# Transformer layer with dilated attention, gated convolution and MLP, with caches

A Trainium2 kernel in raw Bass for eight cores, and a series of changes to it. Each change is traced through the code, then its result is given.

`make_plan` writes one list, `STEPS`, which every engine walks in the same order, taking the kinds that are its own. In the first phase SP loads `x` tiles, the tiles are normalised, transposed into `xnT` and projected through PSUM banks 0 and 1, and attention chunks run through S, M, PV and O steps spread between the projections. Scores use `pp[1]` and `pp[2]`, PV results use banks 6 and 7, and the numerators with their sums go to `NZ` in DRAM. A second phase attends for the sample tokens over the caches, and a third combines the results and runs the output projection and the MLP. All order between engines and DMAs comes from explicit counting semaphores, with the class `Waits` leaving out any wait that the engine has already made.

## The inputs

The reference program's inputs, by name, type and shape, before any split over the cores:

~~~text
x_prompt: float32 [8, 8192, 1024]
x_sample: float32 [128, 8, 1024]
cache_kv_w128: float32 [1, 128, 128, 2, 4, 64]
cache_kv_w512: float32 [1, 128, 512, 2, 4, 64]
cache_kv_w2048: float32 [1, 128, 2048, 2, 4, 64]
state_conv: float32 [1, 128, 2, 256]
norm_attn_g: float32 [1, 1024]
w_in: float32 [1, 1024, 3072]
conv_w: float32 [1, 3, 256]
w_out: float32 [1, 1024, 1024]
norm_mlp_g: float32 [1, 1024]
w_up: float32 [1, 1024, 4096]
w_down: float32 [1, 4096, 1024]
norm_final_g: float32 [1024]
~~~

## The kernel

This version passes the check below. Parts that the changes do not touch are left out, as marked.

~~~python
import numpy as np
from contextlib import ExitStack
import concourse.bass as bass
import concourse.mybir as mybir
from concourse.bass_utils import run_bass_kernel_spmd
F32 = mybir.dt.float32
BF16 = mybir.dt.bfloat16
AF = mybir.ActivationFunctionType
ALU = mybir.AluOpType
NCORES = 8
D = 1024
SEQ = 8192
NSB = 16
NTS = 128
NTOK = SEQ + NTS
EPS = 1e-6
DIL = (1, 4, 16)
VW = 66
WIN = (128, 512, 2048)
NCLS = (1, 4, 8)
MOFF = (0, 1, 5)
class Mem:
    def __init__(self, nc, base=16384, limit=16384 + 212800):
        self.nc, self.off, self.limit = nc, base, limit
        self.n = 0
        self.offs = {}
    def alloc(self, name, shape, dt, at=None):
        nb = int(np.prod(shape[1:])) * (4 if dt == F32 else 2)
        nb = (nb + 63) // 64 * 64
        off = self.off if at is None else at
        t = self.nc.alloc_sbuf_tensor_at("%s_%d" % (name, self.n), list(shape), dt, offset=off)
        self.offs[name] = off
        self.n += 1
        if at is None:
            self.off += nb
            assert self.off <= self.limit, (name, self.off)
        return t
class Waits:
    def __init__(self, e):
        self.e = e
        self.got = {}
    def wait_ge(self, sem, v):
        if v > self.got.get(sem.name, 0):
            self.e.wait_ge(sem, v)
            self.got[sem.name] = v
class Plan:
    def __init__(self):
        self.steps = []
        self.nring = 0
        self.nproj = 0
        self.nev = {"act": 0, "dve": 0}
        self.alt = 0
        self.free = []
        self.nxb = 0
        self.nkv = 0
        self.slot = 0
        self.due = {}
    def add(self, kind, **kw):
        self.steps.append((kind, kw))
    def later(self, slots, kind, **kw):
        self.due.setdefault(self.slot + slots, []).append((kind, kw))
    def proj(self, kind, eng, copies=1, **kw):
        if eng is None:
            eng = ("act", "dve")[self.alt % 2]
            self.alt += 1
        first = self.nev[eng] + 1
        self.nev[eng] += copies
        self.free.append((eng, self.nev[eng]))
        self.steps.append(("proj", dict(kw, kind=kind, n=self.nring, full=self.nproj + 1, eng=eng, first=first,
                                             act=self.nev["act"])))
        self.nring += 1
        self.nproj += 1
    def xb(self, k):
        self.steps.append(("xb", dict(k=k, n=self.nring)))
        self.free.append(("xT", k + 1))
        self.nring += 1
        self.nxb += 1
    def evacs(self):
        return dict(act=self.nev["act"], dve=self.nev["dve"])
def make_plan():
    P = Plan()
    buf_pv = [0, 0, 0]
    buf_halo = [0, 0, 0]
    nhalo = [0, 0]
    held = 2
    def x_tile(k):
        P.add("xc", k=k)
        if k + 4 < 65:
            P.later(2, "xl", k=k + 4)
        P.later(1, "xb", k=k)
    def run_due(kinds):
        rest = []
        for kind, kw in P.due.get(P.slot, []):
            if kind not in kinds:
                rest.append((kind, kw))
            elif kind == "xb":
                P.xb(kw["k"])
            else:
                P.add(kind, **kw)
        P.due[P.slot] = rest
    def block(tiles, chunks, xs):
        ns = len(tiles)
        at = {}
        for i, a in enumerate(chunks):
            at.setdefault(i * (ns - 1) // len(chunks), []).append(a)
        for i, tile in enumerate(tiles):
            run_due(("M",))
            kind, eng, kw = tile
            P.proj(kind, eng, **kw)
            run_due(("PV",))
            for a in at.get(i, ()):
                P.add("S", **a)
                P.later(1, "M", **a)
                P.later(2, "PV", **a)
                P.later(3, "O", **a)
                if a["last"] and a["g"] < 2 and a["st"] < 3:
                    P.later(2, "halo", **a)
            if kind in ("convH", "sconvH"):
                P.later(1, "cv", **kw)
            run_due(("O", "cv", "halo", "xb", "xl"))
            for k in xs.get(i, ()):
                x_tile(k)
            P.slot += 1
    def spread(first, last, start, stop):
        out = {}
        n = max(1, last - first)
        for i in range(last - first):
            out.setdefault(start + i * (stop - start) // n, []).append(first + i)
        return out
    for k in range(4):
        P.add("xl", k=k)
    for k in range(4):
        P.add("xc", k=k)
        P.add("xl", k=k + 4)
        P.xb(k)
    xs_conv = spread(4, 16, 0, 14)
    chunks = []
    for st in range(4):
        tiles = []
        for ct in range(4):
            for cc in range(2):
                for what in ("B", "C", "H"):
                    tiles.append(("conv" + what, "dve" if what == "H" else "act",
                                  dict(ct=ct, cc=cc, k=4 * st + ct, xb=16 * st + 4 * ct + 4)))
        block(tiles, chunks, xs_conv)
        chunks = []
        if st == 2:
            P.add("consts")
        free = [b for b in range(3) if b != held]
        for g in range(3):
            n = 3 * st + g
            d = DIL[g]
            nblk = 16 // d
            kb = free[0] if g != 1 else free[1]
            guard = dict(pv=max(buf_pv[kb], 16 * (n - 1)), halo=buf_halo[kb])
            common = dict(g=g, st=st, kb=kb, qb=n % 2, xb=16 * st + 16, guard=guard)
            tiles = []
            for r in range(8):
                pair = [2 * r, 2 * r + 1]
                tail = [c for c in pair if st == 3 and (g == 2 or c % nblk == nblk - 1)]
                if not tail:
                    tiles.append(("v", None, dict(common, cs=pair)))
                for c in pair if tail else ():
# ... lines 164 to 166 left out
                    else:
                        tiles.append(("v", None, dict(common, cs=[c])))
            nv = len(tiles)
            for ct in range(4):
                for t in range(2):
                    for p in range(2):
                        tiles.append(("qk", None, dict(common, t=t, p=p, ct=ct)))
            xs = {}
            if g == 2:
                xs = spread(16 * (st + 1), 16 * (st + 1) + 7, nv + 4, nv + 16) if st < 3 else {nv + 4: [64]}
                xs_conv = spread(16 * (st + 1) + 7, 16 * (st + 1) + 16, 0, 16)
            block(tiles, chunks, xs)
            chunks = []
            for c in range(16):
                rho, j = c // nblk, c % nblk
                chunks.append(dict(a=16 * n + c, st=st, g=g, c=c, rho=rho, j=j, kb=kb, qb=n % 2, held=held,
                                   prev=not (st == 0 and j == 0), ev=P.evacs(), last=c == 15,
                                   halo=sum(nhalo) if st else 0))
            if g < 2:
                nhalo[g] += st < 3
                buf_pv[kb], buf_halo[kb] = 16 * (n + 1), sum(nhalo)
            else:
# ... lines 189 to 210 left out
def build_nc():
    nc = bass.Bass("TRN2", target_bir_lowering=False)
    dr = lambda n, s, k: nc.dram_tensor(n, list(s), F32, kind=k).ap()
# ... lines 214 to 231 left out
    NZ = dr("NZ", [NTOK, 780], "Internal")
    cvT = nc.dram_tensor("cvT", [256, NTOK], BF16, kind="Internal").ap()
    mem = Mem(nc)
    pp = [nc.alloc_psum_tensor("pp%d" % i, [128, 1024], F32) for i in range(4)]
    def bank(k):
        return pp[k // 2][:, (k % 2) * 512:(k % 2 + 1) * 512]
    def bank_bf(k):
        return bank(k).bitcast(BF16)
# ... lines 240 to 255 left out
    NPT = 3
    PT = [mem.alloc("PT%d" % i, [128, 2, 2, 256], BF16) for i in range(NPT)]
# ... lines 258 to 276 left out
    NKB, NVC, NTE, NPF = 3, 4, 3, 4
# ... lines 278 to 297 left out
    NHR = 4
    hr = [memB.alloc("hr%d" % i, [128, 256], BF16) for i in range(NHR)]
    NH = 8
# ... lines 301 to 307 left out
    def spair(k):
        return pp[1 + k][:, :].rearrange("p (b x) -> p b x", b=2)
    P = make_plan()
    STEPS, FREE = P.steps, P.free
# ... lines 312 to 317 left out
    NSU = len(sunits)
    ACC = (0, 1, 6)
    psA = [bank(ACC[g])[:, 0:260].rearrange("p (h e) -> p h e", h=4) for g in range(3)]
    psD = [pp[1], pp[2]]
    B_M, B_T = 6, 7
    NT_B = 33
    def nsub(T):
        return 2 if T < 32 else 1
    def nsubs_before(T):
        return 2 * T
    with ExitStack() as es:
        sem = lambda n: es.enter_context(nc.semaphore(n))
# ... lines 330 to 367 left out
        def heads(a):
            g, c, rho = a["g"], a["c"], a["rho"]
            if a["j"]:
                return (lambda rows, p: Kc[a["kb"]][rows, p, (c - 1) * 128:c * 128],
                        lambda h: Vc[a["kb"]][:, c - 1, h, 0:65])
            if g == 2:
                return (lambda rows, p: Kc[a["held"]][rows, p, c * 128:(c + 1) * 128],
                        lambda h: Vc[a["held"]][:, c, h, 0:65])
            return (lambda rows, p: KTh[g][rows, p, rho * 128:(rho + 1) * 128],
                    lambda h: Vh[g][:, rho, h, 0:65])
        def tensor_a(e, W):
            W.wait_ge(s_cdve, 1)
            for kind, a in STEPS:
                if kind == "xb":
                    k, n = a["k"], a["n"]
                    psx = bank_bf(n % 2).rearrange("p (k t) -> p k t", k=8)
                    W.wait_ge(s_xn, k + 1)
                    if n >= 2:
                        eng, v = FREE[n - 2]
# ... lines 387 to 390 left out
                elif kind == "proj":
                    n, what = a["n"], a["kind"]
                    b = bank(n % 2)
                    if n >= 2:
                        eng, v = FREE[n - 2]
                        W.wait_ge(s_free[eng], v)
                    W.wait_ge(s_xnT, a["xb"])
                    if what[-1] in "BCH":
                        W.wait_ge(s_ldw[0], 16)
                    else:
                        W.wait_ge(s_ldw[1 + a["g"]], 48)
                    if what in ("v", "kvt"):
                        d = DIL[a["g"]]
                        nblk = 16 // d
                        for i, c in enumerate(a["cs"] if what == "v" else [a["c"]]):
                            rho, j = c // nblk, c % nblk
                            for kc in range(8):
                                toks = xnT[:, kc, :].rearrange("p (m r) -> p r m", r=d)[:, rho, j * 128:(j + 1) * 128]
                                if what == "v":
                                    col = 1536 + a["g"] * 256
                                    ins = e.matmul(b[:, i * 256:(i + 1) * 256], lhsT=toks, rhs=w_in_sb[:, kc, col:col + 256],
                                                   start=kc == 0, stop=kc == 7)
                                else:
                                    kv = w_in_sb[:, kc, 768:2304].rearrange("p (t c) -> p t c", t=2)
                                    ins = e.matmul(b.rearrange("p (t c) -> p t c", t=2), lhsT=toks,
                                                   rhs=kv[:, :, a["g"] * 256:(a["g"] + 1) * 256], start=kc == 0, stop=kc == 7)
                    elif what == "skv":
                        for t in range(2):
                            col = (1 + t) * 768 + a["g"] * 256
                            for kc in range(8):
                                ins = e.matmul(b[:, t * 256:(t + 1) * 256], lhsT=xnT[:, kc, 0:128],
                                               rhs=w_in_sb[:, kc, col:col + 256], start=kc == 0, stop=kc == 7)
                    else:
                        if what in ("qk", "sq"):
                            col = a["t"] * 768 + a["g"] * 256 + a["p"] * 128
                        else:
                            col = 2304 + "BCH".index(what[-1]) * 256 + a["cc"] * 128
                        tok0, ntok = (0, 128) if what[0] == "s" else (a["ct"] * 512, 512)
                        for kc in range(8):
# ... lines 430 to 432 left out
                elif kind == "S":
# ... lines 434 to 439 left out
                    W.wait_ge(s_free["dve"], a["ev"]["dve"])
                    W.wait_ge(s_hk, a["halo"])
                    for p in range(2):
                        if a["prev"]:
# ... lines 444 to 452 left out
                elif kind == "PV":
                    k, c = a["a"], a["c"]
                    _, vprev = heads(a)
                    W.wait_ge(s_mask, k + 1)
                    W.wait_ge(s_hv, a["halo"])
                    if k >= 2:
                        W.wait_ge(s_o, k - 1)
                    po = bank(6 + k % 2)[:, 0:260].rearrange("p (h e) -> p h e", h=4)
                    for h in range(4):
# ... lines 462 to 464 left out
                        ins = e.matmul(po[:, h, :], lhsT=PT[k % NPT][:, hh, p, 128:256], rhs=Vc[a["kb"]][:, c, h, 0:65],
                                       start=not a["prev"], stop=True)
                    ins.then_inc(s_pv, 1)
        def tensor_s(e, W):
            W.wait_ge(s_free["act"], P.nev["act"])
# ... lines 470 to 533 left out
        SLOTS = {1: [("LN", 2), ("LC", 1), ("E", -1, 0)], 3: [("E", -1, 1)], 5: [("y", -1, 0), ("a", 1, 0)],
# ... lines 535 to 553 left out
        ORDER_B = order_b()
        def tensor_b(e, W):
# ... lines 556 to 558 left out
            for kind, T, i, *half in ORDER_B:
# ... lines 560 to 588 left out
                elif kind == "up":
                    N = nsub(T) * 128
# ... lines 591 to 610 left out
        def evac(e, eng, out_ap, in_ap):
            if eng == "act":
                return e.activation(out=out_ap, in_=in_ap, func=AF.Copy)
            return e.tensor_copy(out=out_ap, in_=in_ap)
        def copy_out(e, W, eng, a):
# ... lines 616 to 618 left out
            if what in ("qk", "v", "kvt"):
                W.wait_ge(s_pv, a["guard"]["pv"])
                W.wait_ge(s_hk, a["guard"]["halo"])
                W.wait_ge(s_hv, a["guard"]["halo"])
            if what == "qk":
                d = DIL[a["g"]]
# ... lines 625 to 645 left out
        def scalar_a(e, W):
            W.wait_ge(s_init, 1)
            for kind, a in STEPS:
                if kind == "xc":
                    k = a["k"]
                    W.wait_ge(s_ldx[k % 4], 16 * (k // 4 + 1))
                    if k >= 2:
                        W.wait_ge(s_xT, k - 1)
# ... lines 654 to 659 left out
                    W.wait_ge(s_norm, 2 * k + 2)
                    e.activation(out=rstd[k % 2][:], in_=rstd[k % 2][:], func=AF.Exp, scale=-0.5).then_inc(s_rstd, 1)
                elif kind == "proj" and a["eng"] == "act":
                    n, what = a["n"], a["kind"]
# ... lines 664 to 673 left out
                    N = 128 if what[0] == "s" else 512
                    e.activation(out=dest[:, 0:N], in_=bank(n % 2)[:, 0:N], func=AF.Copy).then_inc(s_free["act"], 1)
                elif kind == "S":
                    k = a["a"]
                    W.wait_ge(s_s, k + 1)
                    if k >= NPT:
                        W.wait_ge(s_pv, k - NPT + 1)
                    ps = spair(k % 2)
                    if a["prev"]:
                        e.activation(out=PT[k % NPT][:].rearrange("p b q x -> p (b q x)"),
                                     in_=ps.rearrange("p b x -> p (b x)"), func=AF.Exp, scale=0.125).then_inc(s_exp, 1)
                    else:
                        e.activation(out=PT[k % NPT][:].rearrange("p b q x -> p (b q) x")[:, :, 128:256],
                                     in_=ps.rearrange("p b (q x) -> p (b q) x", q=2)[:, :, 128:256], func=AF.Exp,
                                     scale=0.125).then_inc(s_exp, 1)
                elif kind == "halo":
                    g, d = a["g"], DIL[a["g"]]
                    W.wait_ge(s_pv, a["a"] + 1)
                    e.activation(out=Vh[g][:].rearrange("p r h e -> p r (h e)"),
                                 in_=Vc[a["kb"]][:].rearrange("p (r j) h e -> p r j (h e)", r=d)[:, :, 16 // d - 1, :],
                                 func=AF.Copy).then_inc(s_hv, 1)
        def scalar_s(e, W):
            W.wait_ge(s_pv, 192)
            for i in range(2):
                W.wait_ge(s_stnz[i], 16 * 96)
            W.wait_ge(s_stcp, 32)
            for g in range(3):
                W.wait_ge(s_ns, g + 1)
                if g:
                    W.wait_ge(s_npv, g)
                e.activation(out=PTn[:].rearrange("k a b q -> k a (b q)"), in_=spair(g % 2)[:, :, 0:256], func=AF.Exp,
                             scale=0.125).then_inc(s_ne, 1)
            for i in range(NSU + 3):
                if i < NSU:
                    u = i
                    bb, g, cl = sunits[u]
                    W.wait_ge(s_ldkv[g], 16 * (bb + 1))
                    if u >= NKB:
                        W.wait_ge(s_kt, u - NKB + 1)
                    e.activation(out=Kb[u % NKB][:], in_=kvc[g][:, cl, 0:256], func=AF.Copy).then_inc(s_kc, 1)
                if 0 <= i - 1 < NSU:
                    u = i - 1
                    W.wait_ge(s_kt, u + 1)
                    if u >= NKB:
                        W.wait_ge(s_ss, u - NKB + 1)
                    e.activation(out=sKTc[u % NKB][:].rearrange("p a k -> p (a k)"), in_=bank_bf(7)[:, 0:256],
                                 func=AF.Copy).then_inc(s_kte, 1)
                if 0 <= i - 2 < NSU:
                    u = i - 2
                    W.wait_ge(s_ss, u + 1)
                    if u >= NTE:
                        W.wait_ge(s_sm, u - NTE + 1)
                    e.activation(out=tmpE[u % NTE][:].rearrange("k (a b) t -> k a (b t)", a=2),
                                 in_=spair(u % 2)[:, :, 0:16], func=AF.Exp, scale=0.125).then_inc(s_se, 1)
        def norm_b(e, W, src, junk, r, n, sem_out, accs):
            e.activation(out=junk, in_=src, func=AF.Square, accum_out=accs[0][r][:]).then_inc(s_bn, 1)
            W.wait_ge(s_bn, 2 * n + 1)
            e.activation(out=accs[1][r][:], in_=accs[0][r][:], func=AF.Ln, scale=1.0 / D, bias=epsb[:, 0:1]).then_inc(s_bn, 1)
            W.wait_ge(s_bn, 2 * n + 2)
            e.activation(out=accs[1][r][:], in_=accs[1][r][:], func=AF.Exp, scale=-0.5).then_inc(sem_out, 1)
        def scalar_b(e, W):
            pst = bank_bf(B_T).rearrange("p (k t) -> p k t", k=8)
            n = 0
            for kind, T, i, *half in ORDER_B:
# ... lines 738 to 750 left out
                elif kind == "up":
                    v = 32 * T + i
                    N = nsub(T) * 128
# ... lines 754 to 757 left out
                    if T % 2 == 0 and T < 32 and i == 13:
                        b = T // 2
                        for g in range(3):
                            e.dma_start(out=kvs[g][b, 0:WIN[g] - 8, :], in_=ck[g][b, 8:WIN[g], :]).then_inc(s_d2d, 16)
                elif kind == "E":
                    W.wait_ge(s_x2, 2 * (nsubs_before(T) + i) + 2)
                    norm_b(e, W, xtB[T % 2][:, i, :], junkB[:], n % 4, n, s_er, (ssB, rsB))
                    n += 1
        RSLOT = {}
# ... lines 767 to 769 left out
        def vector_c(e, W):
            W.wait_ge(s_const, 2)
            e.tensor_copy(out=ident[:], in_=tmpf[:, 0:128]).then_inc(s_cdve, 1)
            W.wait_ge(s_const, 3)
            for hh in range(2):
                e.tensor_copy(out=mask2[:, hh, :], in_=tmpf[:]).then_inc(s_cdve, 1)
        def vector_a(e, W):
            W.wait_ge(s_ldg, 32)
            W.wait_ge(s_init, 1)
            for kind, a in STEPS:
                if kind == "xb":
                    k = a["k"]
                    col0 = (k % 16) * 128
                    W.wait_ge(s_xT, k + 1)
                    e.tensor_tensor(out=xnT[:, :, col0:col0 + 128],
                                    in0=bank_bf(a["n"] % 2).rearrange("p (k t) -> p k t", k=8),
                                    in1=g_attn_sb[:, :].unsqueeze(2).broadcast_to([128, 8, 128]),
                                    op=ALU.mult).then_inc(s_xnT, 1)
                elif kind == "proj" and a["eng"] == "dve":
                    n, what = a["n"], a["kind"]
                    if what[-1] != "H":
                        copy_out(e, W, "dve", a)
                        continue
                    cc = a["cc"]
                    W.wait_ge(s_proj, a["full"])
                    W.wait_ge(s_free["act"], a["act"])
                    if what[0] == "s":
                        W.wait_ge(s_ldsc, 64)
                        e.tensor_tensor(out=ubs[cc][:, :, 2:10], in0=t3(bank(n % 2)[:, 0:128]), in1=t3(Csb[cc][:, 0:128]),
                                        op=ALU.mult).then_inc(s_free["dve"], 1)
                        continue
                    if a["k"]:
                        W.wait_ge(s_cvtail, 2 * a["k"] + cc - 1)
                    e.tensor_tensor(out=ubuf[cc][:, 2:514], in0=bank(n % 2), in1=Csb[cc][:],
                                    op=ALU.mult).then_inc(s_free["dve"], 1)
                elif kind == "cv":
                    cc, k = a["cc"], 2 * a["k"] + a["cc"]
# ... lines 807 to 814 left out
                    e.scalar_tensor_tensor(out=y, in0=u(1), scalar=cw_sb[:, cc, 1:2], in1=y, op0=ALU.mult,
                                           op1=ALU.add).then_inc(s_cvch, 1)
                    W.wait_ge(s_cvch, 2 * k + 1)
                    e.scalar_tensor_tensor(out=y, in0=u(2), scalar=cw_sb[:, cc, 2:3], in1=y, op0=ALU.mult,
                                           op1=ALU.add).then_inc(s_cvch, 1)
                    W.wait_ge(s_cvch, 2 * k + 2)
                    if a["k"]:
                        W.wait_ge(s_stcv[cc], 16 * a["k"])
                    e.tensor_tensor(out=out, in0=gate, in1=y, op=ALU.mult).then_inc(s_cv, 1)
                    if a["k"] < 16:
                        e.tensor_copy(out=ubuf[cc][:, 0:2], in_=ubuf[cc][:, 512:514]).then_inc(s_cvtail, 1)
                elif kind == "M":
# ... lines 827 to 832 left out
                    else:
                        pt = PT[k % NPT][:].rearrange("p b q x -> p (b q) x")[:, :, 128:256]
                        mask = mask2[:, 0, 128:256].unsqueeze(1).broadcast_to([128, 4, 128])
                    e.tensor_tensor(out=pt, in0=pt, in1=mask, op=ALU.mult).then_inc(s_mask, 1)
                elif kind == "O":
                    k = a["a"]
                    W.wait_ge(s_pv, k + 1)
                    if k >= 2:
                        W.wait_ge(s_stnz[k % 2], 16 * (k // 2))
                    e.tensor_copy(out=osb[k % 2][:], in_=bank(6 + k % 2)[:, 0:260].rearrange("p (h e) -> p h e", h=4)
                                  ).then_inc(s_o, 1)
                elif kind == "halo":
                    g, d = a["g"], DIL[a["g"]]
                    nblk = 16 // d
                    W.wait_ge(s_pv, a["a"] + 1)
                    e.tensor_copy(out=KTh[g][:].rearrange("p q (r m) -> p q r m", r=d),
                                  in_=Kc[a["kb"]][:].rearrange("p q (r m) -> p q r m", r=d)[:, :, :, (nblk - 1) * 128:nblk * 128]
                                  ).then_inc(s_hk, 1)
        def vector_s(e, W):
            W.wait_ge(s_pv, 192)
            for i in range(2):
                W.wait_ge(s_stnz[i], 16 * 96)
            W.wait_ge(s_stcp, 32)
            W.wait_ge(s_free["act"], P.nev["act"])
            W.wait_ge(s_free["dve"], P.nev["dve"])
            for g in range(3):
                e.memset(bank(ACC[g])[:, 0:260], 0.0).then_inc(s_acc0, 1)
            W.wait_ge(s_const, 4)
            e.tensor_copy(out=nmask[:, 0, :], in_=tmpf[:, 0:128]).then_inc(s_cdve, 1)
            W.wait_ge(s_const, 5)
            e.tensor_copy(out=nmask[:, 1, :], in_=tmpf[:, 128:256]).then_inc(s_cdve, 1)
            e.tensor_copy(out=nmask[:, 2, :], in_=ident[:]).then_inc(s_cdve, 1)
            for g in range(3):
                W.wait_ge(s_nvt, g + 1)
                e.tensor_copy(out=sVn[g][:, :, 0:64], in_=bank_bf(7)[:, 0:256].rearrange("p (h e) -> p h e", h=4)
                              ).then_inc(s_nv, 1)
                W.wait_ge(s_ne, g + 1)
                W.wait_ge(s_cdve, 6)
                ptn = PTn[:].rearrange("k a b q -> k (a b) q")
                e.tensor_tensor(out=ptn, in0=ptn, in1=nmask[:, g, :].unsqueeze(1).broadcast_to([128, 4, 128]),
                                op=ALU.mult).then_inc(s_nm, 1)
            for i in range(NSU + 3):
                if i < NSU:
                    u = i
                    bb, g, cl = sunits[u]
                    W.wait_ge(s_ldkv[g], 16 * (bb + 1))
                    if u >= NVC:
                        W.wait_ge(s_spv, u - NVC + 1)
                    e.tensor_copy(out=sVc[u % NVC][:, :, 0:64], in_=kvc[g][:, cl, 256:512].rearrange("p (h e) -> p h e", h=4)
                                  ).then_inc(s_vcast, 1)
                if 0 <= i - 2 < NSU:
                    u = i - 2
                    bb, g, cl = sunits[u]
                    W.wait_ge(s_se, u + 1)
                    if u >= NPF:
                        W.wait_ge(s_sz, u - NPF + 1)
                    e.tensor_tensor(out=PTf[u % NPF][:].rearrange("k a b q -> k (a b) q")[:, :, bb * 8:(bb + 1) * 8],
                                    in0=tmpE[u % NTE][:], in1=smask[:, MOFF[g] + cl, :].unsqueeze(1).broadcast_to([128, 4, 8]),
                                    op=ALU.mult).then_inc(s_sm, 1)
                if 0 <= i - 3 < NSU:
                    u = i - 3
                    bb, g, cl = sunits[u]
                    W.wait_ge(s_spv, u + 1)
                    e.memset(PTf[u % NPF][:].rearrange("k a b q -> k (a b) q")[:, :, bb * 8:(bb + 1) * 8], 0.0
                             ).then_inc(s_sz, 1)
            for g in range(3):
                e.tensor_copy(out=osbs[:, g, :], in_=bank(ACC[g])[:, 0:260]).then_inc(s_osbs, 1)
        def vector_b(e, W):
# ... lines 901 to 904 left out
            for kind, T, i, *half in ORDER_B:
                sl = T % 2
                if kind == "a":
# ... lines 908 to 910 left out
                    if q >= 2:
                        W.wait_ge(s_aT, q - 1)
                    e.tensor_tensor(out=Zt[q % 2][:], in0=nzv[:, 0, :, 64], in1=nzv[:, 1, :, 64], op=ALU.add).then_inc(s_bz, 1)
                    W.wait_ge(s_bz, 3 * q + 1)
                    e.tensor_tensor(out=Zt[q % 2][:], in0=Zt[q % 2][:], in1=nzv[:, 2, :, 64], op=ALU.add).then_inc(s_bz, 1)
                    W.wait_ge(s_bz, 3 * q + 2)
                    e.reciprocal(out=Zr[q % 2][:], in_=Zt[q % 2][:]).then_inc(s_bz, 1)
                    W.wait_ge(s_bz, 3 * q + 3)
                    zb = Zr[q % 2][:, :].unsqueeze(1).unsqueeze(3).broadcast_to([128, 3, 4, 64])
                    e.tensor_tensor(out=attn_n[q % 2][:].rearrange("p (g h e) -> p g h e", g=3, h=4), in0=nzv[:, :, :, 0:64],
                                    in1=zb, op=ALU.mult).then_inc(s_an, 1)
                elif kind == "c":
                    q = nsubs_before(T) + i
# ... lines 924 to 926 left out
                    W.wait_ge(s_m, 2 * q + half[0] + 1)
                    e.tensor_tensor(out=xh, in0=xh, in1=bank(B_M), op=ALU.add).then_inc(s_x1, 1)
                elif kind == "n":
                    q = nsubs_before(T) + i
# ... lines 931 to 933 left out
                    e.tensor_scalar(out=xn1[q % 2][:], in0=xrow, scalar1=rsB[RSLOT["c", T, i]][:, 0:1], scalar2=None,
                                    op0=ALU.mult).then_inc(s_xn1, 1)
                elif kind == "d":
                    q = nsubs_before(T) + i
# ... lines 938 to 943 left out
                elif kind == "up":
                    v = 32 * T + i
                    N = nsub(T) * 128
# ... lines 947 to 949 left out
                    e.tensor_tensor(out=h1T[v % NH][:, 0:N], in0=hr[v % NHR][:, 0:N], in1=hr[v % NHR][:, 0:N],
                                    op=ALU.mult).then_inc(s_h1, 1)
                elif kind == "x2":
                    W.wait_ge(s_dn, 32 * T + 32)
                    W.wait_ge(s_x1, 2 * (nsubs_before(T) + nsub(T)))
                    for s in range(nsub(T)):
                        for half in range(2):
                            xh = xtB[sl][:, s, half * 512:(half + 1) * 512]
                            e.tensor_tensor(out=xh, in0=xh, in1=psD[s][:, half * 512:(half + 1) * 512],
                                            op=ALU.add).then_inc(s_x2, 1)
                elif kind == "y":
                    xrow = xtB[sl][:, i, :]
# ... lines 962 to 964 left out
                    e.scalar_tensor_tensor(out=xrow, in0=xrow, scalar=rsB[RSLOT["E", T, i]][:, 0:1], in1=gfb[:], op0=ALU.mult,
                                           op1=ALU.mult).then_inc(s_y, 1)
        def sample_consts(e, W, step, keep):
            t0 = tmpf[:, 0:128]
            step(e.memset(smask[:], 0.0))
            step(e.memset(smask[:, 0, :], 1.0))
            keep([[-1, 8]], ALU.is_ge, 0.0, 0, 1, smask[:, 0, :])
            for rho in range(4):
                step(e.memset(smask[:, 1 + rho, rho:rho + 1], 1.0))
                step(e.memset(smask[:, 1 + rho, rho + 4:rho + 5], 1.0))
                step(e.memset(smask[0:1, 1 + rho, rho + 4:rho + 5], 0.0))
            for rho in range(7):
                step(e.memset(smask[:, 5 + rho, rho:rho + 1], 1.0))
            step(e.memset(smask[:, 12, 7:8], 1.0))
            blk = [[-8, 16], [0, 8]]
            W.wait_ge(s_cdve, 3)
            t1 = tmpf[:, 128:256]
            step(e.memset(t0, 1.0))
            keep([[1, 128]], ALU.is_ge, 0.0, 0, -1, t0)
            e.affine_select(out=t3(t0), in_=t3(t0), pattern=blk, compare_op=ALU.is_ge, fill=0.0, base=0,
                            channel_multiplier=1).then_inc(s_const, 1)
            step(e.memset(t1, 0.0))
            keep([[1, 128]], ALU.not_equal, 1.0, 0, -1, t1)
            keep([[1, 128]], ALU.not_equal, 1.0, -4, -1, t1)
            e.affine_select(out=t3(t1), in_=t3(t1), pattern=blk, compare_op=ALU.is_ge, fill=0.0, base=0,
                            channel_multiplier=1).then_inc(s_const, 1)
        def pool(e):
            W = Waits(e)
            chain = [0]
            def step(ins):
                ins.then_inc(s_pool, 1)
                chain[0] += 1
                W.wait_ge(s_pool, chain[0])
            def keep(pattern, cmp, fill, base, cm, ap):
                step(e.affine_select(out=ap, in_=ap, pattern=pattern, compare_op=cmp, fill=fill, base=base,
                                     channel_multiplier=cm))
            e.memset(epsb[:], EPS).then_inc(s_const, 1)
            t0 = tmpf[:, 0:128]
            step(e.memset(t0, 0.0))
            e.affine_select(out=t0, in_=t0, pattern=[[-1, 128]], compare_op=ALU.not_equal, fill=1.0, base=0,
                            channel_multiplier=1).then_inc(s_const, 1)
            W.wait_ge(s_cdve, 1)
            step(e.memset(tmpf[:], 1.0))
            keep([[-1, 128]], ALU.is_ge, 0.0, 0, 1, t0)
            e.affine_select(out=tmpf[:, 128:256], in_=tmpf[:, 128:256], pattern=[[1, 128]], compare_op=ALU.is_ge, fill=0.0,
                            base=0, channel_multiplier=-1).then_inc(s_const, 1)
            w_in_v = w_in.rearrange("(k p) e -> p k e", p=128)
            e.dma_start(out=w_in_sb[:, :, 2304:3072], in_=w_in_v[:, :, 2304:3072]).then_inc(s_ldw[0], 16)
            for g in range(3):
                for t in (2, 0, 1):
                    cols = slice(t * 768 + g * 256, t * 768 + (g + 1) * 256)
                    e.dma_start(out=w_in_sb[:, :, cols], in_=w_in_v[:, :, cols]).then_inc(s_ldw[1 + g], 16)
            for i in range(3):
                e.memset(Vc[i][:, :, :, 64:VW], 1.0)
            for g in range(2):
                e.memset(Vh[g][:, :, :, 64:VW], 1.0)
            for g in range(3):
                e.memset(sVn[g][:, :, 64:VW], 1.0)
            for i in range(2):
                ins = e.memset(ubuf[i][:, 0:2], 0.0)
            ins.then_inc(s_init, 1)
            for kind, a in STEPS:
                if kind == "xc":
                    k = a["k"]
                    W.wait_ge(s_rstd, k + 1)
                    e.tensor_scalar(out=xn[k % 2][:], in0=xt[k % 4][:], scalar1=rstd[k % 2][:, 0:1], scalar2=None,
                                    op0=ALU.mult).then_inc(s_xn, 1)
                elif kind == "consts":
                    sample_consts(e, W, step, keep)
                elif kind == "proj" and a["kind"][-1] == "H":
                    cc, k = a["cc"], a["k"]
                    W.wait_ge(s_free["dve"], FREE[a["n"]][1])
                    W.wait_ge(s_ldcw, 32)
                    if k:
                        W.wait_ge(s_cv, 2 * k - 1 + cc)
                    if k == 16:
                        out, u = t3(ybuf[cc][:, 0:128]), ubs[cc][:, :, 0:8]
                    else:
                        out, u = ybuf[cc][:], ubuf[cc][:, 0:512]
                    e.tensor_scalar(out=out, in0=u, scalar1=cw_sb[:, cc, 0:1], scalar2=None,
                                    op0=ALU.mult).then_inc(s_tap, 1)
            W.wait_ge(s_proj, P.nproj)
            w_out_v = w_out.rearrange("(k p) e -> p k e", p=128)
            for kc in range(8):
                e.dma_start(out=w_out_sb[:, kc, :], in_=w_out_v[:, kc, :]).then_inc(s_wo, 16)
            w_up_v = w_up.rearrange("(k p) e -> p k e", p=128)
            for cb in range(8):
                e.dma_start(out=w_up_sb[:, :, cb * 512:(cb + 1) * 512],
                            in_=w_up_v[:, :, cb * 512:(cb + 1) * 512]).then_inc(s_wu[cb], 16)
            W.wait_ge(s_pv, 192)
            W.wait_ge(s_stcp, 32)
            for i in range(2):
                W.wait_ge(s_stnz[i], 16 * 96)
            for i in range(NVC):
                e.memset(sVc[i][:, :, 64:VW], 1.0)
            for i in range(NPF):
                ins = e.memset(PTf[i][:], 0.0)
            ins.then_inc(s_init, 1)
            W.wait_ge(s_stkvs, 48 * 16)
            w_down_v = w_down.rearrange("(c p) e -> p c e", p=128)
            for cb in range(8):
                e.dma_start(out=w_down_sb[:, cb * 4:(cb + 1) * 4, :],
                            in_=w_down_v[:, cb * 4:(cb + 1) * 4, :]).then_inc(s_wd[cb], 16)
        def sync_a(e, W):
            e.dma_start(out=g_attn_sb[:], in_=g_attn.rearrange("(k p) -> p k", p=128),
                        allow_slow_non_contiguous=True).then_inc(s_ldg, 16)
            e.dma_start(out=g_mlp_sb[:], in_=g_mlp.rearrange("(k p) -> p k", p=128),
                        allow_slow_non_contiguous=True).then_inc(s_ldg, 16)
            for cc in range(2):
                e.dma_start(out=cw_sb[:, cc, :], in_=conv_w[:, cc * 128:(cc + 1) * 128].rearrange("j p -> p j"),
                            allow_slow_non_contiguous=True).then_inc(s_ldcw, 16)
            for cc in range(2):
                for j in range(2):
                    e.dma_start(out=ubs[cc][:, :, j], in_=sconv[:, j, cc * 128:(cc + 1) * 128].rearrange("b p -> p b"),
                                allow_slow_non_contiguous=True).then_inc(s_ldsc, 16)
            for kind, a in STEPS:
                if kind == "xl":
                    k = a["k"]
                    if k >= 4:
                        W.wait_ge(s_xn, k - 3)
                    src = xp[k * 128:(k + 1) * 128, :] if k < 64 else xs[:, :]
                    e.dma_start(out=xt[k % 4][:], in_=src).then_inc(s_ldx[k % 4], 16)
                elif kind == "O":
                    k, g, d = a["a"], a["g"], DIL[a["g"]]
                    n0 = (a["st"] * 2048) // d + 128 * a["j"]
                    dst = NZ.rearrange("(n r) c -> r n c", r=d)[a["rho"], n0:n0 + 128, g * 260:(g + 1) * 260]
                    W.wait_ge(s_o, k + 1)
                    e.dma_start(out=dst, in_=osb[k % 2][:].rearrange("p h e -> p (h e)")).then_inc(s_stnz[k % 2], 16)
                elif kind == "proj" and a["kind"] == "kvt":
                    k, g, d = a["k"], a["g"], DIL[a["g"]]
                    rho = a["c"] // (16 // d)
                    W.wait_ge(s_free[a["eng"]], a["first"])
                    e.dma_start(out=kvp[g].rearrange("(i r) c -> r i c", r=d)[rho], in_=kvst[k % 2][:]
                                ).then_inc(s_stkv[k % 2], 16)
                elif kind == "cv":
                    cc, k = a["cc"], a["k"]
                    tok0, ntok = (SEQ, 128) if k == 16 else (k * 512, 512)
                    W.wait_ge(s_cv, 2 * k + cc + 1)
                    e.dma_start(out=cvT[cc * 128:(cc + 1) * 128, tok0:tok0 + ntok],
                                in_=cvo[cc][:, 0:ntok]).then_inc(s_stcv[cc], 16)
                    if k == 15:
                        e.dma_start(out=convp.rearrange("j c -> c j")[cc * 128:(cc + 1) * 128, :], in_=ubuf[cc][:, 512:514],
                                    allow_slow_non_contiguous=True).then_inc(s_stcp, 16)
        def sync_s(e, W):
            for g in range(3):
                a = P.skv[g]
                W.wait_ge(s_free[a["eng"]], a["first"])
                for bb in range(NSB):
                    e.dma_start(out=kvs[g][bb, WIN[g] - 8:WIN[g], :], in_=kvss[g][bb * 8:(bb + 1) * 8, :]).then_inc(s_stkvs, 16)
            W.wait_ge(s_cv, 34)
            for i in range(2):
                W.wait_ge(s_stnz[i], 16 * 96)
                W.wait_ge(s_stcv[i], 16 * 17)
            W.wait_ge(s_stkv[0], 16 * ((P.nkv + 1) // 2))
            W.wait_ge(s_stkv[1], 16 * (P.nkv // 2))
            W.wait_ge(s_stcp, 32)
            def load_pair(i):
                if i >= len(spairs):
                    return
                bb, g = spairs[i]
                if i >= 3:
                    W.wait_ge(s_kc, pair_end[i - 3])
                    W.wait_ge(s_vcast, pair_end[i - 3])
                e.dma_start(out=kvc[g][:], in_=ck[g][bb].rearrange("(m r) c -> m r c", r=DIL[g])[:, 0:NCLS[g], :]
                            ).then_inc(s_ldkv[g], 16)
            for i in range(len(spairs)):
                load_pair(i)
            for cc in range(2):
                for j in range(2):
                    e.dma_start(out=convs[:, j, cc * 128:(cc + 1) * 128].rearrange("b p -> p b"), in_=ubs[cc][:, :, 8 + j],
                                allow_slow_non_contiguous=True).then_inc(s_stcs, 16)
            W.wait_ge(s_osbs, 3)
            e.dma_start(out=NZ[SEQ:SEQ + 128, :], in_=osbs[:].rearrange("p g e -> p (g e)")).then_inc(s_stnzs, 16)
# ... lines 1138 to 1172 left out
        def tensor(e):
            W = Waits(e)
            tensor_a(e, W)
            tensor_s(e, W)
            tensor_b(e, W)
        def scalar(e):
            W = Waits(e)
            scalar_a(e, W)
            scalar_s(e, W)
            scalar_b(e, W)
            W.wait_ge(s_d2d, 16 * 48)
        def vector(e):
            W = Waits(e)
            vector_c(e, W)
            vector_a(e, W)
            vector_s(e, W)
            vector_b(e, W)
        def sync(e):
            W = Waits(e)
            sync_a(e, W)
            sync_s(e, W)
            sync_b(e, W)
# ... lines 1195 to 1201 left out
def kernel(x_prompt, x_sample, cache_kv_w128, cache_kv_w512, cache_kv_w2048, state_conv,
# ... lines 1203 to 1223 left out
    R = res.results
# ... lines 1225 to 1235 left out
~~~

## The check

Each version is built for the chip and then run in the instruction-level simulator with its race detector on. The run must end, and the outputs must be finite and agree with the reference within bounds. A version can fail by a data race (a PSUM bank conflict among them), a semaphore race, a deadlock, NaN or inf, wrong values, a read of memory that it has not written, or a refusal by the build. The simulator fills memory that was never written with NaN and refuses most reads of bytes that still belong to an earlier tile.

## Change 1, to the kernel above

This one passes the check and is taken as given; a later change starts from it.

~~~diff
--- before.py
+++ after.py
@@ -849,10 +849,6 @@
                                   in_=Kc[a["kb"]][:].rearrange("p q (r m) -> p q r m", r=d)[:, :, :, (nblk - 1) * 128:nblk * 128]
                                   ).then_inc(s_hk, 1)
         def vector_s(e, W):
-            W.wait_ge(s_pv, 192)
-            for i in range(2):
-                W.wait_ge(s_stnz[i], 16 * 96)
-            W.wait_ge(s_stcp, 32)
             W.wait_ge(s_free["act"], P.nev["act"])
             W.wait_ge(s_free["dve"], P.nev["dve"])
             for g in range(3):
~~~

## Change 2, to the kernel above

~~~diff
--- before.py
+++ after.py
@@ -85,9 +85,10 @@
     held = 2
     def x_tile(k):
         P.add("xc", k=k)
+        P.later(1, "xn", k=k)
+        P.later(2, "xb", k=k)
         if k + 4 < 65:
             P.later(2, "xl", k=k + 4)
-        P.later(1, "xb", k=k)
     def run_due(kinds):
         rest = []
         for kind, kw in P.due.get(P.slot, []):
@@ -117,7 +118,7 @@
                     P.later(2, "halo", **a)
             if kind in ("convH", "sconvH"):
                 P.later(1, "cv", **kw)
-            run_due(("O", "cv", "halo", "xb", "xl"))
+            run_due(("O", "cv", "halo", "xn", "xb", "xl"))
             for k in xs.get(i, ()):
                 x_tile(k)
             P.slot += 1
@@ -128,9 +129,8 @@
             out.setdefault(start + i * (stop - start) // n, []).append(first + i)
         return out
     for k in range(4):
-        P.add("xl", k=k)
-    for k in range(4):
         P.add("xc", k=k)
+        P.add("xn", k=k)
         P.add("xl", k=k + 4)
         P.xb(k)
     xs_conv = spread(4, 16, 0, 14)
@@ -785,6 +785,11 @@
                                     in0=bank_bf(a["n"] % 2).rearrange("p (k t) -> p k t", k=8),
                                     in1=g_attn_sb[:, :].unsqueeze(2).broadcast_to([128, 8, 128]),
                                     op=ALU.mult).then_inc(s_xnT, 1)
+                elif kind == "xn":
+                    k = a["k"]
+                    W.wait_ge(s_rstd, k + 1)
+                    e.tensor_scalar(out=xn[k % 2][:], in0=xt[k % 4][:], scalar1=rstd[k % 2][:, 0:1], scalar2=None,
+                                    op0=ALU.mult).then_inc(s_xn, 1)
                 elif kind == "proj" and a["eng"] == "dve":
                     n, what = a["n"], a["kind"]
                     if what[-1] != "H":
@@ -998,6 +1003,8 @@
             def keep(pattern, cmp, fill, base, cm, ap):
                 step(e.affine_select(out=ap, in_=ap, pattern=pattern, compare_op=cmp, fill=fill, base=base,
                                      channel_multiplier=cm))
+            w_in_v = w_in.rearrange("(k p) e -> p k e", p=128)
+            e.dma_start(out=w_in_sb[:, :, 2304:3072], in_=w_in_v[:, :, 2304:3072]).then_inc(s_ldw[0], 16)
             e.memset(epsb[:], EPS).then_inc(s_const, 1)
             t0 = tmpf[:, 0:128]
             step(e.memset(t0, 0.0))
@@ -1008,8 +1015,6 @@
             keep([[-1, 128]], ALU.is_ge, 0.0, 0, 1, t0)
             e.affine_select(out=tmpf[:, 128:256], in_=tmpf[:, 128:256], pattern=[[1, 128]], compare_op=ALU.is_ge, fill=0.0,
                             base=0, channel_multiplier=-1).then_inc(s_const, 1)
-            w_in_v = w_in.rearrange("(k p) e -> p k e", p=128)
-            e.dma_start(out=w_in_sb[:, :, 2304:3072], in_=w_in_v[:, :, 2304:3072]).then_inc(s_ldw[0], 16)
             for g in range(3):
                 for t in (2, 0, 1):
                     cols = slice(t * 768 + g * 256, t * 768 + (g + 1) * 256)
@@ -1024,13 +1029,12 @@
                 ins = e.memset(ubuf[i][:, 0:2], 0.0)
             ins.then_inc(s_init, 1)
             for kind, a in STEPS:
-                if kind == "xc":
-                    k = a["k"]
-                    W.wait_ge(s_rstd, k + 1)
-                    e.tensor_scalar(out=xn[k % 2][:], in0=xt[k % 4][:], scalar1=rstd[k % 2][:, 0:1], scalar2=None,
-                                    op0=ALU.mult).then_inc(s_xn, 1)
-                elif kind == "consts":
+                if kind == "consts":
                     sample_consts(e, W, step, keep)
+                    for cc in range(2):
+                        for j in range(2):
+                            e.dma_start(out=ubs[cc][:, :, j], in_=sconv[:, j, cc * 128:(cc + 1) * 128].rearrange("b p -> p b"),
+                                        allow_slow_non_contiguous=True).then_inc(s_ldsc, 16)
                 elif kind == "proj" and a["kind"][-1] == "H":
                     cc, k = a["cc"], a["k"]
                     W.wait_ge(s_free["dve"], FREE[a["n"]][1])
@@ -1066,6 +1070,8 @@
                 e.dma_start(out=w_down_sb[:, cb * 4:(cb + 1) * 4, :],
                             in_=w_down_v[:, cb * 4:(cb + 1) * 4, :]).then_inc(s_wd[cb], 16)
         def sync_a(e, W):
+            for k in range(4):
+                e.dma_start(out=xt[k][:], in_=xp[k * 128:(k + 1) * 128, :]).then_inc(s_ldx[k], 16)
             e.dma_start(out=g_attn_sb[:], in_=g_attn.rearrange("(k p) -> p k", p=128),
                         allow_slow_non_contiguous=True).then_inc(s_ldg, 16)
             e.dma_start(out=g_mlp_sb[:], in_=g_mlp.rearrange("(k p) -> p k", p=128),
@@ -1073,15 +1079,10 @@
             for cc in range(2):
                 e.dma_start(out=cw_sb[:, cc, :], in_=conv_w[:, cc * 128:(cc + 1) * 128].rearrange("j p -> p j"),
                             allow_slow_non_contiguous=True).then_inc(s_ldcw, 16)
-            for cc in range(2):
-                for j in range(2):
-                    e.dma_start(out=ubs[cc][:, :, j], in_=sconv[:, j, cc * 128:(cc + 1) * 128].rearrange("b p -> p b"),
-                                allow_slow_non_contiguous=True).then_inc(s_ldsc, 16)
             for kind, a in STEPS:
                 if kind == "xl":
                     k = a["k"]
-                    if k >= 4:
-                        W.wait_ge(s_xn, k - 3)
+                    W.wait_ge(s_xn, k - 3)
                     src = xp[k * 128:(k + 1) * 128, :] if k < 64 else xs[:, :]
                     e.dma_start(out=xt[k % 4][:], in_=src).then_inc(s_ldx[k % 4], 16)
                 elif kind == "O":
~~~

The change moves the `xn` scaling from `pool` to `vector_a` as its own step, delays "xb" by a slot, issues the first `xt` and `w_in` loads earlier, and moves the `sconv` loads to `pool`. Two things are to be checked: whether each "xb" precedes every projection whose `s_xnT` count includes it, and whether `xt`, `xn` and `rstd` are rewritten only after their last readers finish.

`x_tile(k)` in slot s puts "xc" in s, "xn" in s+1 and "xb" in s+2, and `P.slot` runs on across blocks. In the first block `spread(4, 16, 0, 14)` starts tiles 7, 11 and 15 in slots 3, 8 and 12, so their "xb" steps stand in 5, 10 and 14. The projections that ask for 8, 12 and 16 begin in slots 6, 12 and 18. In later stages the same three tiles start in slots 0, 7 and 14 of the conv block, with "xb" in 2, 9 and 16. Every count is reached by an earlier step.

Load k+4 into `xt[k % 4]` waits for `s_xn` at k+1. That scaling waited for `s_rstd` at k+1, raised by the last activation of tile k, so both readers are done.

At "xc" ACT waits for `s_xT` at k-1, so tile k-2 is transposed, and that transpose waited for `s_xn` at k-1. `rstd[k % 2]` is thus rewritten after its DVE reader, and `xn[k % 2]`, behind `s_rstd`, after its transposes. Tiles start in distinct slots, so "xb" k-2 precedes "xc" k and no circle forms.

Verdict: it passes the check.

Result: the version passed the check.

## Change 3, on top of change 1

~~~diff
--- before.py
+++ after.py
@@ -143,9 +143,7 @@
                     tiles.append(("conv" + what, "dve" if what == "H" else "act",
                                   dict(ct=ct, cc=cc, k=4 * st + ct, xb=16 * st + 4 * ct + 4)))
         block(tiles, chunks, xs_conv)
-        chunks = []
-        if st == 2:
-            P.add("consts")
+        P.add("d2d", b=4 * st)
         free = [b for b in range(3) if b != held]
         for g in range(3):
             n = 3 * st + g
@@ -176,6 +174,7 @@
                 xs = spread(16 * (st + 1), 16 * (st + 1) + 7, nv + 4, nv + 16) if st < 3 else {nv + 4: [64]}
                 xs_conv = spread(16 * (st + 1) + 7, 16 * (st + 1) + 16, 0, 16)
             block(tiles, chunks, xs)
+            P.add("d2d", b=4 * st + g + 1)
             chunks = []
             for c in range(16):
                 rho, j = c // nblk, c % nblk
@@ -411,9 +410,10 @@
                                     ins = e.matmul(b[:, i * 256:(i + 1) * 256], lhsT=toks, rhs=w_in_sb[:, kc, col:col + 256],
                                                    start=kc == 0, stop=kc == 7)
                                 else:
-                                    kv = w_in_sb[:, kc, 768:2304].rearrange("p (t c) -> p t c", t=2)
-                                    ins = e.matmul(b.rearrange("p (t c) -> p t c", t=2), lhsT=toks,
-                                                   rhs=kv[:, :, a["g"] * 256:(a["g"] + 1) * 256], start=kc == 0, stop=kc == 7)
+                                    for t in range(2):
+                                        col = 768 + t * 768 + a["g"] * 256
+                                        ins = e.matmul(b[:, t * 256:(t + 1) * 256], lhsT=toks,
+                                                       rhs=w_in_sb[:, kc, col:col + 256], start=kc == 0, stop=kc == 7)
                     elif what == "skv":
                         for t in range(2):
                             col = (1 + t) * 768 + a["g"] * 256
@@ -692,11 +692,11 @@
                     e.activation(out=Vh[g][:].rearrange("p r h e -> p r (h e)"),
                                  in_=Vc[a["kb"]][:].rearrange("p (r j) h e -> p r j (h e)", r=d)[:, :, 16 // d - 1, :],
                                  func=AF.Copy).then_inc(s_hv, 1)
+                elif kind == "d2d":
+                    b = a["b"]
+                    for g in range(3):
+                        e.dma_start(out=kvs[g][b, 0:WIN[g] - 8, :], in_=ck[g][b, 8:WIN[g], :]).then_inc(s_d2d, 16)
         def scalar_s(e, W):
-            W.wait_ge(s_pv, 192)
-            for i in range(2):
-                W.wait_ge(s_stnz[i], 16 * 96)
-            W.wait_ge(s_stcp, 32)
             for g in range(3):
                 W.wait_ge(s_ns, g + 1)
                 if g:
@@ -1025,7 +1025,7 @@
                     W.wait_ge(s_rstd, k + 1)
                     e.tensor_scalar(out=xn[k % 2][:], in0=xt[k % 4][:], scalar1=rstd[k % 2][:, 0:1], scalar2=None,
                                     op0=ALU.mult).then_inc(s_xn, 1)
-                elif kind == "consts":
+                elif kind == "d2d" and a["b"] == 8:
                     sample_consts(e, W, step, keep)
                 elif kind == "proj" and a["kind"][-1] == "H":
                     cc, k = a["cc"], a["k"]
~~~

The change adds "d2d" steps issuing cache copies from `scalar_a`, keys `sample_consts` to one, splits the "kvt" matmul by `t`, and drops a `chunks` reset and the opening `scalar_s` waits. Two things are to be checked: whether both halves of the "kvt" bank accumulate all eight `kc` terms under their `start` flags, and whether each attention chunk enters `STEPS` exactly once.

In "kvt" `b` is one bank of 512 fp32 columns, `kc` is the outer loop and `t` the inner, and both halves have `start=kc == 0`. By the Trainium skill's PSUM page a starting matmul clears the written-bits of the whole bank on its quadrants. The start of t=1 clears the bits of columns 0:256, so t=0 at kc=1 overwrites its first term and ends with seven. That is a fault, but `tail` is empty before `st == 3`.

Chunks of st=0, g=2 have n=2 and `a` from 32 to 47. The conv block of st=1 enters them in `STEPS`. With the reset gone, the g=0 block of st=1 enters them again. The first pass took ACT to `W.wait_ge(s_s, 48)`, so on the second pass `W.wait_ge(s_s, 33)` emits nothing.

PE writes the scores of chunk 32 once more into `spair(0)`, which is `pp[1]`, and ACT's Exp reads `pp[1]` with no wait for that write. Two engines use one bank unordered, two stages before "kvt". The `kvs` copies that `scalar_b` still issues repeat the "d2d" writes, later again.

Verdict: it fails with a data race.

Result: the version failed with a data race.

~~~text
PsumBankConflict: PSUM bank conflict (core 0): Activation READ(pp1) and the earlier PE WRITE(pp1) both use PSUM bank 2, partitions 0-31, and nothing orders them: the earlier instruction is PE instruction #2027 and engine Activation is only synchronized with PE instructions through #2024. Two engines may not access one 2048-byte PSUM bank within the same 32-partition quadrant at the same time, reads included and whether or not their bytes overlap (here partitions 0-127 on PE and 0-127 on Activation): the bank is one single-ported RAM per partition and the hardware does not arbitrate. On trn2 the NEFF runs to completion and NRT reports TRAINIUM_NC_ERROR_TYPE_PSUM_COLLISION (NRT_EXEC_COMPLETED_WITH_ERR, code 1004), a colliding read can return corrupted data and a colliding Activation or DVE write is mostly dropped; measured for every pairing of a PE write, an Activation read or write and a DVE read or write in one block, clean across quadrants and across banks. Order the two with a semaphore wait, or put them on different banks. (neuron-cc's scheduler fences such pairs, in a pass concourse does not run; Tile serializes the accesses to each PSUM bank.)
[cut]
~~~

## Change 4, on top of change 2

~~~diff
--- before.py
+++ after.py
@@ -1029,12 +1029,13 @@
                 ins = e.memset(ubuf[i][:, 0:2], 0.0)
             ins.then_inc(s_init, 1)
             for kind, a in STEPS:
-                if kind == "consts":
+                if kind == "xc":
+                    k = a["k"]
+                    W.wait_ge(s_rstd, k + 1)
+                    e.tensor_scalar(out=xn[k % 2][:], in0=xt[k % 4][:], scalar1=rstd[k % 2][:, 0:1], scalar2=None,
+                                    op0=ALU.mult).then_inc(s_xn, 1)
+                elif kind == "consts":
                     sample_consts(e, W, step, keep)
-                    for cc in range(2):
-                        for j in range(2):
-                            e.dma_start(out=ubs[cc][:, :, j], in_=sconv[:, j, cc * 128:(cc + 1) * 128].rearrange("b p -> p b"),
-                                        allow_slow_non_contiguous=True).then_inc(s_ldsc, 16)
                 elif kind == "proj" and a["kind"][-1] == "H":
                     cc, k = a["cc"], a["k"]
                     W.wait_ge(s_free["dve"], FREE[a["n"]][1])
~~~

The change adds to `pool` an "xc" branch that scales `xt` into `xn` and increments `s_xn`, and removes from its "consts" branch the `sconv` loads into `ubs`. Two things are to be checked: whether `xn[k % 2]` is written once per tile so that `s_xn` counts tiles, and whether `ubs` is loaded and `s_ldsc` reaches 64 before `vector_a` needs them.

The plan's prologue adds "xc" 0 and then "xn" 0. At "xc" `pool` waits for `s_rstd` at 1, writes `xn[0]` and raises `s_xn`. At "xn" `vector_a` waits for the same `s_rstd` at 1, writes the same `xn[0]` and raises `s_xn` too. DVE's wait on `s_init` orders it only behind `pool`'s instructions up to the last opening memset. One ACT increment releases both engines and neither waits for the other, so the two writes of `xn[0]` race at the first tile.

Both store equal values, but the count does harm of its own. Tile 0 alone takes `s_xn` to 2, and PE's `W.wait_ge(s_xn, k + 1)` for tile 1 asks for 2, so a transpose can read `xn[1]` before anything wrote it.

In the version it starts from, the "consts" branch issues four loads into `ubs`, and 4 times 16 makes the 64 of `W.wait_ge(s_ldsc, 64)`. The diff deletes all four, which leaves that wait at 0 of 64. This second fault belongs to the sample tile, after 64 prompt tiles, so the race on `xn[0]` is met first.

Verdict: it fails with a data race.

Result: the version failed with a data race.

~~~text
RaceCondition: Single-core race (core 0)
WRITE(xn0_12_55) without proper synchronization with prior op WRITE(xn0_12_55) which is Pool instruction #31, but this WRITE is only synchronized with Pool instructions through #30.
Prior Instruction I-44058 :  PL TensorScalarPtr out=[dt.bfloat16@xn0_12_55_set:[[1024, 128], [1, 1024]]] in=[dt.float32@xt0_8_51_set:[[1024, 128], [1, 1024]], dt.float32@rstd0_43_86_set:[[1, 128], [1, 1]]] op0=AluOpType.mult reverse0=False op1=AluOpType.bypass reverse1=False apply_transpose=False is_tensor_scalar_addr=False is_scalar_tensor_tensor=False is_tensor_tensor_scan=False negate_second_output=False  update:S[xn]++1
[cut]
~~~
